# A change to a kernel

A Trainium2 kernel in raw Bass. Each change is traced through the code before it is run; then its result is given, and at the end why.

## The inputs

From the reference program:

~~~python
D_MODEL = 1024
BATCH = 1
SEQ = 512
DEPTH = 1
MIX_W = D_MODEL
HEAD_DIM = 64
ATTN_W = MIX_W // 2
N_ATTN_HEADS = ATTN_W // HEAD_DIM
N_KV_HEADS = 2
KV_W = N_KV_HEADS * HEAD_DIM
WINDOW = 128
BLOCK = 128
RET_W = MIX_W - ATTN_W
N_RET_HEADS = 4
RET_HEAD_DIM = RET_W // N_RET_HEADS
RET_CHUNK = 128
IN_W = ATTN_W + 2 * KV_W + 4 * RET_W
D_FF = 2816
CONV_WIDTH = 3
RMS_EPS = 1e-6
GN_EPS = 1e-6
MASK_VALUE = -1e30
DA_HEADS = 8
DA_V_DIM = 2 * HEAD_DIM
NSA_HEADS = 16
NSA_GROUPS = 2
NSA_HPG = NSA_HEADS // NSA_GROUPS
CMP_BLOCK = 32
CMP_STRIDE = 16
CMP_HIDDEN = 256
SLC_BLOCK = 64
SLC_TOPN = 16
WIN = 512
Q_BLOCK = 128
SLC_Q_BLOCK = 64
ROPE_THETA = 10000.0
EPS = 1e-6
NEG_INF = -1e30
FORCE_SCORE = 1e9
DA_QK_W = DA_HEADS * 2 * HEAD_DIM
DA_V_W = DA_HEADS * DA_V_DIM
NSA_Q_W = NSA_HEADS * HEAD_DIM
NSA_KV_W = NSA_GROUPS * HEAD_DIM
NSA_GATE_W = 3 * NSA_HEADS
IN_WIDTHS = (DA_QK_W, DA_QK_W, DA_V_W, NSA_Q_W) + (NSA_KV_W,) * 6 + (NSA_GATE_W, D_MODEL, D_MODEL)
def setup_inputs(seed=0):
    out = dict(first_inputs(seed))
    for name, value in second_inputs(seed + 1).items():
        if name != "x":
            out[name + "_2"] = value
    return out
def setup_inputs(seed=0):
    import zlib
    import numpy as np
    out = dict(_drawn_inputs(seed))
    spreads = {}
    factors = {'mix_post_norm': 3.039,
     'ffn_pre_norm': 3.095,
     'conv_b': 5.607,
     'ffn_post_norm': 4.585,
     'ffn1_norm_2': 4.334,
     'mix_norm_2': 2.907,
     'da_head_norm_2': 16.144,
     'cmp_pos_2': 7.091,
     'ffn2_norm_2': 4.927}
    for name, (base, spread) in spreads.items():
        noise = np.random.default_rng([zlib.crc32(name.encode()), seed]).standard_normal(out[name].shape)
        drawn = base * np.exp(spread * noise) if base else spread * noise
        out[name] = __import__('jax').numpy.asarray(drawn.astype(out[name].dtype))
    for name, factor in factors.items():
        out[name] = (out[name] * factor).astype(out[name].dtype)
    return out
~~~

## The kernel

This version passes the check below. Parts that the changes do not touch are left out, as marked.

~~~python
from contextlib import ExitStack
import numpy as np
import concourse.bass as bass
from concourse import mybir
F32 = mybir.dt.float32
F32R = mybir.dt.float32r
BF16 = mybir.dt.bfloat16
ACT = mybir.ActivationFunctionType
ALU = mybir.AluOpType
AX = mybir.AxisListType
P = 128
SEQ = 512
# ... lines 13 to 25 left out
HD = 64
# ... lines 27 to 83 left out
def program(nc, t, out, stop=None):
# ... lines 85 to 90 left out
    with ExitStack() as ctx:
        def sb(name, shape, dt=F32):
            return ctx.enter_context(nc.sbuf_tensor(name, shape, dt))
        def sem(name):
            return ctx.enter_context(nc.semaphore(name))
# ... lines 96 to 108 left out
        lam_pr = sb("lam_pr", [P, 2, HD])
# ... lines 110 to 167 left out
        lam_in = at("lam_in", 60, [P, 2, 2, HD])
# ... lines 169 to 183 left out
        qkd = at("qkd", 0, [P, 16, SEQ])
# ... lines 185 to 190 left out
        Kh = at("Kh", 40, [P, 2, 2, SEQ], F32R)
# ... lines 192 to 196 left out
        w2k = at("w2k", 32, [P, 2, 2, HD])
        w2v = at("w2v", 33, [P, 2, HD])
# ... lines 199 to 202 left out
        kcv = at("kcv", 88, [P, 2, SEQ])
        cA = at("cA", 68, [P, 2, 16, 62])
        hid = at("hid", 64, [P, 2, 2, 62])
        hid4 = at("hid4", 65, [P, 2, 2, 4, 32])
        kraw = at("kraw", 8, [P, 2, SEQ])
        ksw = at("ksw", 36, [P, 2, 2, SEQ])
        swp_n = at("swp_n", 12, [P, 2, SEQ])
        ksl = at("ksl", 76, [P, 2, 2, SEQ], F32R)
        ksh = at("ksh", 84, [P, 2, 2, SEQ], F32R)
        gates = at("gates", 96, [P, TT, 48])
        cst = at("cst", 97.25, [P, 2, 3, 32])
        kcb = at("kcb", 96.75, [P, 2, 2, 32])
        CS = [at("CS0", 67.75, [P, 32, 32]), at("CS1", 52, [P, 32, 32])]
        CAh = at("CAh", 32, [P, 2, 2, SEQ], F32R)
        CAl = at("CAl", 40, [P, 2, 2, SEQ], F32R)
        PU = at("PU", 64, [P, 2, 1280])
        AUh = at("AUh", 48, [P, 1280], F32R)
        AUl = at("AUl", 53, [P, 1280], F32R)
        QSn = at("QSn", 58, [P, 2, SEQ], F32R)
        olo = at("olo", 62, [P, SEQ])
        gst = [at("gst0", 0, [P, SEQ]), at("gst1", 2, [P, SEQ])]
        ring = at("ring", 0, [P, 4, SEQ])
        mrg = [at("mrg0", 16, [P, 4, SEQ]), at("mrg1", 64, [P, 4, SEQ])]
        mtmp = at("mtmp", 72, [P, SEQ])
        HT2h = at("HT2h", 76, [P, KT, SEQ], F32R)
        HT2l = at("HT2l", 32, [P, KT, SEQ], F32R)
        y_dram = nc.dram_tensor("y_dram", [TT, P, D], F32, kind="Internal").ap()
        g_dram = nc.dram_tensor("g_dram", [16, P, SEQ], F32, kind="Internal").ap()
        def qn(c):
            return qn_half[c // 4][:, c % 4, :]
        def qnr(c):
            return qnr_half[c // 4][:, c % 4, :]
        def mrg_tile(c):
            return mrg[c // 4][:, c % 4, :]
        UNIT = [(3, 0, 0), (2, 1, 0), (0, 1, 384), (1, 2, 0)]
        HALVES = [n for n in range(32) if n % 8 != 7]
        HALF_AT = {s: 4 + n for n, s in enumerate(HALVES)}
        SCORE_AT = {3: 0, 2: 512, 0: 896, 1: 1024}
        TURN_USE = ((0, 0), (1, 2))
        ps = [ctx.enter_context(nc.psum_tensor(f"ps{b}", [P, 512], F32)) for b in range(8)]
        in_x = [sem(f"in_x{tt}") for tt in range(TT)]
        in_c = sem("in_c")
        in_rope = sem("in_rope")
        in_post = sem("in_post")
        in_gain = sem("in_gain")
        in_pos = sem("in_pos")
        in_cw = sem("in_cw")
        w_raw = [sem(f"w_raw{s}") for s in range(SLOTS)]
        w_hi = sem("w_hi")
        w_lo = sem("w_lo")
        w_used = sem("w_used")
        t_done = sem("t_done")
        free = [sem(f"free{b}") for b in range(8)]
        full = [sem(f"full{b}") for b in range(8)]
        boot = sem("boot")
        boot2 = sem("boot2")
        boot3 = sem("boot3")
        x_ready = sem("x_ready")
        n_sq = sem("n_sq")
        r_sum = sem("r_sum")
        r_std = sem("r_std")
        xn_ready = sem("xn_ready")
        ht_hi = sem("ht_hi")
        roped = sem("roped")
        swapped = [sem(f"swapped{u}") for u in range(2)]
        post_used = sem("post_used")
        r_sq = sem("r_sq")
        l_max = sem("l_max")
        l_prob = sem("l_prob")
        l_hi = sem("l_hi")
        l_low = sem("l_low")
        l_done = sem("l_done")
        ct_hi = sem("ct_hi")
        ct_lo = sem("ct_lo")
        gn_mv = sem("gn_mv")
        gn_sd = sem("gn_sd")
        gn_rs = sem("gn_rs")
        cat_ret = sem("cat_ret")
        staged = sem("staged")
        st_hi = sem("st_hi")
# ... lines 283 to 288 stand in the diff
        qk_hi = sem("qk_hi")
        ks_f = sem("ks_f")
        ks_hi = sem("ks_hi")
        ks_lo = sem("ks_lo")
        vs_hi = sem("vs_hi")
        in_c2 = sem("in_c2")
        hid_v = sem("hid_v")
        kcb_zero = sem("kcb_zero")
        u_ready = sem("u_ready")
        g_ready = sem("g_ready")
        y_ready = sem("y_ready")
        u_max = sem("u_max")
        u_gate = sem("u_gate")
        u_prob = sem("u_prob")
        u_hi = sem("u_hi")
        o_low = sem("o_low")
        ca_hi = sem("ca_hi")
        vc_hi = sem("vc_hi")
        vc_zero = sem("vc_zero")
        yn_hi = sem("yn_hi")
        yn_lo = sem("yn_lo")
        mt_f = sem("mt_f")
        mt_hi = sem("mt_hi")
        mt_lo = sem("mt_lo")
        yd_out = sem("yd_out")
        yd_in = sem("yd_in")
        in_cwv = sem("in_cwv")
        g_out = [sem(f"g_out{u}") for u in range(2)]
        g_in = [sem(f"g_in{u}") for u in range(4)]
        g_sig = sem("g_sig")
        y_hi = sem("y_hi")
        y_lo = sem("y_lo")
        da_sq = sem("da_sq")
        da_ss = sem("da_ss")
        da_sd = sem("da_sd")
        da_fin = sem("da_fin")
        cm_a = sem("cm_a")
        cm_s = sem("cm_s")
        cm_e = sem("cm_e")
        cm_p = sem("cm_p")
        f_out = sem("f_out")
        s_out = sem("s_out")
        LOCAL = [(0, 0, 0, 0), (0, 128, 128, 1), (1, 0, 384, 2), (1, 256, 640, 3)]
        TOTAL = 32
        TWIN_AT = {CHUNK0["vda"] + 4: (0,), CHUNK0["vda"] + 7: (1,), CHUNK0["nsf"]: (2, 3), CHUNK0["nsf"] + 1: (4, 5),
                   CHUNK0["nsf"] + 2: (6, 7)}
        HIGH_AT = (2, 6, 10, 18, 26)
        LOW_AT = (6, 10, 14, 22, 30)
        def qk_parts(head):
# ... lines 338 to 343 stand in the diff
            return 8 + t - t // 9 - 1 if t % 9 and t < 27 else None
        GAIN = [gpre0, gpre, gpre, gpre, gpre4]
        BEFORE = {1: ("out1", KT), 2: ("down1", FT), 3: ("down2", FT), 4: ("out2", KT)}
        AFTER = ["qa", "up1", "up2", "rope_dq", "up3"]
        def exists(t):
            return 0 <= t < TOTAL
        def width(t):
            return (t % 4 + 1) * P
        def span(it, scale, const, size):
            return slice(it * scale + const, it * scale + const + size)
        def four(a):
            return a.rearrange("p (k n) -> p k n", k=4)
        def bank_t(tt, half):
            return 2 * tt + half
        SWAP0 = {"rope_r": 0, "rope_dq": 8, "rope_dk": 16, "nsf": 24, "rope_q": 26}
        def swap_parts(n):
            return [(64, 0, 64), (0, 64, 64)] if n < 8 else [(32, 0, 32), (0, 32, 32), (96, 64, 32), (64, 96, 32)]
        def swap_done(n):
            return 16 * sum(len(swap_parts(j)) for j in range(n % 2, n + 1, 2))
        block = ctx.enter_context(nc.Block())
        @block.sync
        def _(sp):
            for tt in range(TT):
                sp.dma_start(X[:, tt, :], t["x"][tt * P:(tt + 1) * P, :]).then_inc(in_x[tt], 16)
            w = t["w_all"]
            for n in range(SLOTS):
                sp.dma_start(raw[:, n, :], w[n]).then_inc(w_raw[n], 16)
            def swap(stage, c, bank, use, src, dst):
                n = SWAP0[stage] + c
                sp.wait_ge(free[bank], FREED[stage][bank] + use + 1)
                at_least(sp, roped, n - 1)
                for a, b, size in swap_parts(n):
                    sp.dma_start(dst[b:b + size, :], src[a:a + size, :]).then_inc(swapped[n % 2], 16)
            def swaps(m):
                c = m - CHUNK0["rope_r"]
                if 0 <= c < 8 and on("rope_r"):
                    swap("rope_r", c, 6 + c % 2, c // 2, qkr[:, c, :], swp_r[:, c % 2, :])
                for stage, src, tile0, dst in (("rope_dq", qkd, 0, swp_d), ("rope_dk", qkd, 8, swp_d)):
                    c = m - CHUNK0[stage]
                    if 0 <= c < 8 and on(stage):
                        swap(stage, c, c % 4, c // 4, src[:, tile0 + c, :], dst[:, c % 2, :])
                c = m - CHUNK0["rope_q"]
                if 0 <= c < 8:
                    swap("rope_q", c, 6 + c % 2, c // 2, qn(c), qnr(c))
# ... lines 388 to 394 stand in the diff
                            sp.dma_start(Kh[other, u, comp, :].bitcast(F32), Kh[own, u, comp, :].bitcast(F32)).then_inc(k_twin, 16)
                if m == CHUNK0["nsf"] + 3 and on("nsf"):
                    for c in range(2):
                        swap("nsf", c, 7, 2 + c, kraw[:, c, :], swp_n[:, c, :])
                if m == CHUNK0["nst"] + 2 and on("cmp"):
                    for tt in range(TT):
                        sp.wait_ge(da_fin, tt + 1)
                        sp.dma_start(y_dram[tt], YD[:, tt, :]).then_inc(yd_out, 16)
                if m == CHUNK0["rope_q"] + 1 and on("cmp"):
                    sp.wait_ge(yd_out, 16 * TT)
                    sp.dma_start(cw1v[:].rearrange("p j n -> p (j n)"), t["cw1"][1]).then_inc(in_cwv, 16)
                c = m - CHUNK0["nsa"]
                if 0 <= c < 16:
                    sp.wait_ge(free[7], FREED["nsa"][7] + c + 1)
                    sp.dma_start(g_dram[c], gst[c % 2][:]).then_inc(g_out[c % 2], 16)
            for n in range(SLOTS, n_chunks):
                sp.wait_ge(w_used, n - SLOTS + 1)
                sp.dma_start(raw[:, n % SLOTS, :], w[n]).then_inc(w_raw[n % SLOTS], 16)
                swaps(n - SLOTS)
            if stop is None:
                for tt in range(TT):
                    sp.wait_ge(f_out, tt + 1)
                    sp.dma_start(out[tt * P:(tt + 1) * P, :], XN[:, tt, :]).then_inc(s_out, 16)
                sp.wait_ge(s_out, TT * 16)
            else:
                k = sum(4 for s in ("out1", "down1", "down2", "out2") if on(s))
                sp.wait_ge(x_ready, k)
                sp.dma_start(out.rearrange("(t p) d -> p t d", p=P), X[:]).then_inc(s_out, 16)
                sp.wait_ge(s_out, 16)
        @block.gpsimd
        def _(pl):
            def everywhere(v):
                return v.rearrange("(a n) -> a n", a=1).broadcast_to((P, v.shape[0]))
            def load(dst, src, s):
                pl.dma_start(dst, src).then_inc(s, 16)
            load(gains[:], t["gains"], in_c)
            load(ident[:], t["c_ident"], in_c)
            load(gpre0[:], everywhere(t["g_pre"][0]), in_gain)
            load(cos[:], t["c_cos_r"], in_c2)
            load(sin[:], t["c_sin_r"], in_c2)
            load(masks_f[:], t["c_masks"], in_c2)
            load(sinks[:], everywhere(t["attn_sinks"]), in_c2)
            load(lam_in[:].rearrange("p a b d -> p (a b d)"), everywhere(t["da_lambda"]), in_c2)
            load(decay[:], t["c_decay"], in_c2)
            load(conv[:], t["conv"], in_c2)
            load(cmask[:], t["c_cmask"], in_c2)
            load(cvalid[:], t["c_cvalid"], in_c2)
            if on("local"):
                pl.wait_ge(roped, 8)
                load(cos[:], t["c_cos_n"], in_rope)
                load(sin[:], t["c_sin_n"], in_rope)
                pl.wait_ge(l_prob, 8)
                load(gpost[:], everywhere(t["mix_post"]), in_post)
            if on("ret"):
                def gated(h):
                    one = slice(h * P, (h + 1) * P)
                    pl.wait_ge(free[4 + h % 2], FREED["ret"][4 + h % 2] + h // 2 + 1)
                    pool.tensor_tensor(CAT[:, :, one], CAT[:, :, one], sg[:, :, one], ALU.mult).then_inc(cat_ret, 1)
                for b in (1, 3, 5, 7):
                    pl.wait_ge(free[b], FREED["ret"][b])
                for h in range(4):
                    gated(h)
                load(gpre[:], everywhere(t["g_pre"][1]), in_gain)
            if on("out1"):
                pl.wait_ge(post_used, 1)
                load(gpost[:], everywhere(t["ffn_post"]), in_post)
            for i in (2, 3):
                pl.wait_ge(xn_ready, 4 * i)
                load(gpre[:], everywhere(t["g_pre"][i]), in_gain)
            if on("da"):
# ... lines 465 to 485 stand in the diff
                pl.wait_ge(roped, 8 + 16)
                for m in range(2):
                    other = slice(HD * (1 - m), HD * (1 - m) + HD)
                    for u in range(2):
                        last = pool.memset(Kl[other, u, m, :].bitcast(F32), 0.0)
                last.then_inc(st_zero, 1)
                qk_low(0, 0)
                v_low(0, 0)
                qk_low(0, 1)
                for head in range(2, 8):
                    qk_low(0, head)
                    v_low(0, head - 1)
                v_low(0, 7)
                if on("cmp"):
                    pool.drain()
                    load(posT[:], t["posT"], in_pos)
                    load(cw1k[:].rearrange("p j n -> p (j n)"), t["cw1"][0], in_cw)
                pl.wait_ge(full[6], FILLED["da"][6] + TOTAL)
                load(cos[:], t["c_cos_n"], in_rope)
                load(sin[:], t["c_sin_n"], in_rope)
            if on("cmp"):
                def inputs(kv):
                    pl.wait_ge(free[7], FREED["nsf"][7] + kv + 1)
                    for jp in range(2):
                        for g in range(2):
                            h = slice(64 * g, 64 * g + 64)
                            src = kcv[h, kv, :].rearrange("p (n r a) -> p r n a", r=8, a=2)
                            pool.drain()
                            for part in range(2):
                                x = src[:, :, part:part + N_CMP, jp]
                                pz = posT[h, kv, 16 * part:16 * part + 16].rearrange("p (j a) -> p j a", a=2)[:, :, jp:jp + 1].broadcast_to((64, 8, N_CMP))
                                last = pool.tensor_tensor(cA[64 * jp:64 * jp + 64, kv, 8 * part:8 * part + 8, g * 31:(g + 1) * 31], x, pz, ALU.add)
                    last.then_inc(cm_a, 1)
                pl.wait_ge(in_pos, 16)
                inputs(0)
                load(w2k[:], t["w2k"], in_cw)
                load(w2v[:], t["w2v"], in_cw)
                inputs(1)
            if on("nsa"):
                def queries(h):
                    u = h % 2
                    own, other = slice(HD * u, HD * u + HD), slice(HD * (1 - u), HD * (1 - u) + HD)
                    x = qnr(h // 2)[own, :]
                    pool.drain()
                    pool.tensor_copy(QSn[own, u, :], x)
                    pool.drain()
                    pool.tensor_tensor(QSn[other, u, :], x, QSn[own, u, :], ALU.subtract).then_inc(staged, 1)
                    pool.drain()
                def weigh(s):
                    pl.wait_ge(u_gate, s + 1)
                    for i, b, o in UNIT:
                        p = PU[:, (s + 1) % 2, SCORE_AT[i]:SCORE_AT[i] + (i + 1) * P]
                        last = pool.tensor_scalar(p, p, ugg[:, s % 2, i:i + 1], None, ALU.mult)
                    last.then_inc(u_prob, 1)
                pl.wait_ge(roped, 27)
                pl.wait_ge(full[1], FILLED["cmp"][1] + 1)
                queries(0)
                queries(1)
                weigh(0)
                for s in range(32):
                    if s < 31:
                        weigh(s + 1)
                    h = s // 2 + 2
                    if s % 2 == 0 and h < 16:
                        if h % 2 == 0:
                            pl.wait_ge(roped, 26 + h // 2 + 1)
                        pl.wait_ge(full[2], FILLED["nsa"][2] + s + 2)
                        queries(h)
                pl.wait_ge(full[6], FILLED["nsa"][6] + 16)
                for u in range(2):
                    pl.wait_ge(g_out[u], 16 * 8)
                for j in range(4):
                    pl.dma_start(ring[:, j, :], g_dram[8 + j]).then_inc(g_in[j], 16)
                pl.wait_ge(free[6], FREED["nsa"][6] + 16)
                for tt in range(TT):
                    pl.dma_start(YD[:, tt, :], y_dram[tt]).then_inc(yd_in, 16)
                load(gpost[:], everywhere(t["final"]), in_post)
                load(gpre4[:], everywhere(t["g_pre"][4]), in_gain)
                for j in range(4, 16):
                    c = j - 4
                    stage, c = ("pns", c) if c < 8 else ("pda", c - 8)
                    pl.wait_ge(free[c % 4], FREED[stage][c % 4] + c // 4 + 1)
                    pl.dma_start(ring[:, j % 4, :], g_dram[(8 + j) % 16]).then_inc(g_in[j % 4], 16)
        @block.tensor
        def _(pe):
# ... lines 571 to 687 left out
            def scores(t):
# ... lines 689 to 691 left out
                if i == 0:
                    pe.wait_ge(st_lo, qk_parts(t // 4) + 4)
                    pe.wait_ge(k_twin, 32 * (t // 4) + 32)
                for m in range(2):
# ... lines 696 to 698 left out
                    tensor.matmul(dst, Qst[:, u, m, q], Kh[:, u, m, 0:w], start=True, stop=False)
# ... lines 700 to 708 left out
            def values(t):
# ... lines 710 to 712 left out
                if t % 4 == 0:
                    pe.wait_ge(st_lo, v_parts(t // 4))
# ... lines 715 to 757 left out
            if on("local"):
# ... lines 759 to 772 left out
                def local_turn(h):
                    x = PL[:, h % 2, :]
                    def turned(dst, i, own):
                        a = LOCAL[i][2] + (P if own and i else 0)
# ... lines 777 to 903 left out
            if on("cmp"):
# ... lines 905 to 924 left out
                def cmp_vals():
                    pe.wait_ge(hid_v, 1)
                    bank_free("cmp", 1, 1)
                    for g in range(2):
                        for ht in range(2):
                            last = tensor.matmul(ps[1][:, g * HD:(g + 1) * HD], hid4[:, ht, g, :, :].rearrange("p a n -> p (a n)"), w2v[:, ht, :],
# ... lines 931 to 1096 left out
        def _(ac):
            def split(k, it=0):
# ... lines 1099 to 1102 left out
                scalar.copy(Wh[:, s, :], raw[:, s, :]).then_inc(w_hi, 1)
# ... lines 1104 to 1116 left out
            def to_ht(stage, dst, gain=None):
                for k in range(KT):
                    filled(stage, k)
                    if gain is None:
                        scalar.copy(dst[:, k, :], ps[k][:]).then_inc(ht_hi, 1)
# ... lines 1122 to 1132 left out
            def high_tile(i, tt):
                q = slice(tt * P, (tt + 1) * P)
                for half in range(2):
                    b = bank_t(tt, half)
                    filled(NORMS[i], b)
                    scalar.copy(HTh[:, 4 * half:4 * half + 4, q], four(ps[b][:])).then_inc(ht_hi, 1)
# ... lines 1139 to 1183 left out
                                  accum_out=ss[:, b:b + 1]).then_inc(r_sq, 1)
            def product_root(i, tt):
                ac.wait_ge(r_sum, 4 * (i - 1) + tt + 1)
                scalar.activation(pstd[:, tt:tt + 1], pstd[:, tt:tt + 1], ACT.Sqrt, scale=1.0 / D, bias=eps[:]).then_inc(r_std, 1)
            def up_conv(stage, i):
                for n in range(2 * FT):
                    c, it = n % 4, n // 4
                    if n == 2 * FT - 4:
                        first_high(stage, i)
                    split(CHUNK0[stage] + n + LEAD)
                    tile = n // 2 if c % 2 == 0 else FT + n // 2
                    if c % 2 == 0:
                        ac.wait_ge(y_ready, n // 2 + 1)
                    chunk_done(stage, n)
                    scalar.activation(U[:, c, :], ps[c][:], ACT.Identity, scale=conv[:, tile, 2:3], bias=conv[:, tile, 3:4]).then_inc(u_ready, 1)
                    if c % 2:
                        ac.wait_ge(free[c - 1], it + (FREED[stage][c - 1] + 1))
                        scalar.activation(GU[:, c // 2, :], U[:, c - 1, :], ACT.Gelu_apprx_tanh).then_inc(g_ready, 1)
            def up_swiglu(stage, i):
                for n in range(2 * FT):
                    c, it = n % 4, n // 4
                    if n == 2 * FT - 4:
                        first_high(stage, i)
                    split(CHUNK0[stage] + n + LEAD)
                    if c % 2 == 0:
                        at_least(ac, free[c + 1], it + FREED[stage][c + 1])
                        chunk_done(stage, n)
                        scalar.activation(GU[:, c // 2, :], ps[c][:], ACT.Silu).then_inc(free[c], 1)
            def first_high(stage, i):
                if i == 1:
                    ac.wait_ge(y_ready, Y_LEAD + 2)
                else:
                    ac.wait_ge(free[1], FREED[stage][1] + 2)
                    ac.wait_ge(free[3], FREED[stage][3] + 1)
                for k in range(Y_LEAD):
                    scalar.copy(Yh[:, k, :], Y[:, k, :]).then_inc(y_hi, 1)
            def down(stage, i):
                if i == 1:
                    ac.wait_ge(y_ready, FT + 2)
                else:
                    for b in (1, 3):
                        ac.wait_ge(free[b], FREED[stage][b])
                for c in range(FT - TAIL + 1):
                    k = c + Y_LEAD
                    at_least(ac, w_used, CHUNK0[stage] + k - Y_SLOTS + 1)
                    scalar.copy(Yh[:, k % Y_SLOTS, :], Y[:, k, :]).then_inc(y_hi, 1)
                    split(CHUNK0[stage] + c + LEAD)
            def exps(t):
                w = width(t)
                u = t % 2
                for m in range(2):
                    b = 2 * u + m
                    ac.wait_ge(mx_done, 2 * t + m + 1)
                    scalar.activation(Pb2[:, u, m, 0:w], ps[b][:, 0:w], ACT.Exp, bias=nmx[:, u, m:m + 1],
                                      accum_out=rs[:, u, m:m + 1]).then_inc(free[b], 1)
            def high(t):
                w = width(t)
                u = t % 2
                filled("da", 4 + u, t // 2)
                at_least(ac, full[6], FILLED["da"][6] + t - 1)
                scalar.copy(ATdh[:, u, 0, 0:w], ps[4 + u][:, 0:w]).then_inc(at_hi, 1)
            def da_out(t):
                filled("da", 6, t)
                scalar.activation(YD[:, t % 4, span(0, 2 * P, t // 4 * P, P)], ps[6][:, 0:P], ACT.Copy,
                                  scale=rr[:, t % STEPS, 0:1]).then_inc(free[6], 1)
            def nsf_out(c):
                chunk_done("nsf", c)
                if c >= 2:
                    ac.wait_ge(st_lo, qk_parts((4, 7)[c - 2]) + 4)
                dst = kcv[:, c, :] if c < 2 else kraw[:, c - 2, :]
                scalar.copy(dst, ps[7][:]).then_inc(free[7], 1)
            def attention():
                exps(0)
                v_high(0)
                exps(1)
                qk_high(1)
                for t in range(TOTAL):
                    if nsf_ends(t) is not None:
                        nsf_out(nsf_ends(t))
                    if exists(t - 2):
# ... lines 1264 to 1273 stand in the diff
                        q_high(head, 0)
                    if t % 4 == 3 and head < 8:
                        q_high(head, 1)
                    if t % 4 == 0 and t:
                        v_high(t // 4)
                    if t in HIGH_AT:
# ... lines 1280 to 1296 stand in the diff
                u = head % 2
                if head == 0:
                    ac.wait_ge(free[6], FREED["da"][6])
                scalar.copy(Vst[:, u, 0, :].rearrange("p (t n) -> p t n", t=TT), vd[:, :, head * P:head * P + P]).then_inc(st_hi, 1)
            ac.wait_ge(boot, 1)
            scalar.activation(std[:, 0:1], eps[:], ACT.Sqrt)
            scalar.drain()
            squares(0, 0)
            squares(0, 1)
            split(0)
            high_tile(0, 0)
            squares(0, 2)
            high_tile(0, 1)
            squares(0, 3)
            split(1)
            high_tile(0, 2)
            split(2)
            high_tile(0, 3)
            split(3)
            split(4)
            for c in range(4):
                split(CHUNK0["qa"] + c + LEAD)
                chunk_done("qa", c)
                for m in range(2):
                    own = slice(HD * m, HD * m + HD)
                    last = scalar.activation(qa[c // 2][own, 2 * (c % 2) + m, :], ps[c][own, :], ACT.Copy, scale=HD ** -0.5)
                last.then_inc(qk_hi, 1)
            split(CHUNK0["kva"] + LEAD)
            chunk_done("kva", 0)
            for kv in range(2):
                for half in range(2):
                    last = scalar.copy(kah[64 * half:64 * half + 64, kv, :], ps[0][64 * kv:64 * kv + 64, :])
            last.then_inc(qk_hi, 1)
            split(CHUNK0["kva"] + 1 + LEAD)
            chunk_done("kva", 1)
            scalar.copy(vhla[:, :, :, 0:HD], ps[1][:].rearrange("p (t g d) -> p t g d", t=TT, g=2)).then_inc(qk_hi, 1)
            ac.wait_ge(boot2, 1)
            scalar.activation(lam_e[:], lam_s[:], ACT.Exp).then_inc(boot3, 1)
            if on("local"):
                def rope_out(c):
                    split(CHUNK0["rope_r"] + c + LEAD)
                    chunk_done("rope_r", c)
                    scalar.copy(qkr[:, c, :], ps[6 + c % 2][:]).then_inc(free[6 + c % 2], 1)
                def local_exps(h):
                    u = h % 2
                    ac.wait_ge(l_max, h + 1)
                    scalar.activation(lsk[:, u, :], lmx[:, u, :], ACT.Exp, bias=sinks[:, h:h + 1])
                    for b, o, p, i in LOCAL:
                        w = P if i == 0 else 2 * P
                        last = scalar.activation(PL[:, u, p:p + w], ps[b][:, o:o + w], ACT.Exp, bias=lmx[:, u, i:i + 1],
                                                 accum_out=lsum[:, u, i:i + 1])
                        if i % 2:
                            last.then_inc(free[b], 1)
                def local_high(h):
                    filled("local", 2, h)
                    if h:
                        ac.wait_ge(full[4 + (h - 1) % 2], FILLED["local"][4 + (h - 1) % 2] + (h - 1) // 2 + 1)
                    scalar.copy(ALh[:, 0:512], ps[2][:]).then_inc(l_hi, 1)
                    filled("local", 3, h)
                    scalar.copy(ALh[:, 512:896], ps[3][:, 0:384]).then_inc(l_hi, 1)
                def local_low_rows(h):
                    b = 4 + h % 2
                    filled("local", b, h // 2)
                    if h:
                        ac.wait_ge(l_done, h)
                    scalar.copy(llo[HD:P, :], ps[b][HD:P, :]).then_inc(l_low, 1)
                rope_out(0)
                local_exps(0)
                rope_out(1)
                local_exps(1)
                for h in range(8):
                    local_high(h)
                    if h:
                        local_low_rows(h - 1)
                    if h < 6:
                        local_exps(h + 2)
                        rope_out(h + 2)
                local_low_rows(7)
            if on("vg"):
                splits_t("vg")
# ... lines 1377 to 1379 left out
            if on("ret"):
# ... lines 1381 to 1383 left out
                def ret_high(h):
                    filled("cat", 6 + h % 2, h // 2)
                    scalar.copy(HTh[:, 4 + h, :], ps[6 + h % 2][:]).then_inc(ht_hi, 1)
                chunk_done("vg", KT - 1)
                ac.wait_ge(l_done, 8)
                for k in range(4):
                    scalar.copy(HTh[:, k, :], CATT[:, k, :]).then_inc(ht_hi, 1)
# ... lines 1391 to 1406 left out
            if on("rope_dq"):
                rope("rope_dq", 2, qkd, 0, HD ** -0.5)
                rope("rope_dk", 2, qkd, 8)
            if on("vda"):
# ... lines 1411 to 1415 left out
                for tt in range(TT):
                    bank_done("vda", tt, 1)
                    scalar.copy(vd[:, tt, 512:], ps[bank_t(tt, 1)][:]).then_inc(free[bank_t(tt, 1)], 1)
# ... lines 1419 to 1427 left out
            if on("nst"):
                split(CHUNK0["nst"] + 1 + LEAD)
                chunk_done("nst", 2)
                for tt in range(TT):
                    for m in range(2):
                        scalar.copy(vhl[m][:, tt, :, 0:HD], ps[tt][:, m * P:(m + 1) * P].rearrange("p (g d) -> p g d", g=2))
# ... lines 1434 to 1436 left out
            if on("cmp"):
# ... lines 1438 to 1441 left out
                def cmp_keys():
                    filled("cmp", 0, 1)
                    ac.wait_ge(kcb_zero, 1)
                    for u in range(2):
                        h = slice(HD * u, HD * u + HD)
                        last = scalar.copy(kcb[h, :, u, 0:N_CMP], ps[0][h, 0:2 * N_CMP].rearrange("p (g n) -> p g n", g=2))
                    last.then_inc(free[0], 1)
                def query(c):
                    chunk_done("rope_q", c)
                    scalar.activation(qn(c), ps[6 + c % 2][:], ACT.Copy, scale=HD ** -0.5).then_inc(free[6 + c % 2], 1)
# ... lines 1452 to 1454 left out
                def cmp_high(g):
                    for f in range(2):
                        filled("cmpa", 2 + g + f, TURN_USE[g][f])
                        scalar.copy(CAh[:, g, f, :], ps[2 + g + f][:]).then_inc(ca_hi, 1)
                for c in range(8):
                    query(c)
                    split(CHUNK0["rope_q"] + c + LEAD)
                    if c == 1:
                        ac.wait_ge(cm_a, 2)
                        ac.wait_ge(ks_f, 1)
                        scalar.copy(ksh[:].rearrange("p a g n -> p (a g n)"), ksw[:].rearrange("p a g n -> p (a g n)")).then_inc(ks_hi, 1)
# ... lines 1466 to 1471 left out
                    if c == 6:
                        filled("cmp", 1, 1)
                        ac.wait_ge(vc_zero, 1)
                        for a in range(4):
                            q = slice(32 * a, 32 * a + 32)
                            last = scalar.copy(vcz[q, :, a, 0:HD], ps[1][q, 0:2 * HD].rearrange("p (g d) -> p g d", g=2))
# ... lines 1478 to 1480 left out
            if on("nsa"):
# ... lines 1482 to 1489 left out
                def unit_high(s):
                    filled("nsa", 3, s)
                    scalar.copy(AUh[:, 0:512], ps[3][:]).then_inc(u_hi, 1)
                    filled("nsa", 4, s)
                    scalar.copy(AUh[:, 512:1024], ps[4][:]).then_inc(u_hi, 1)
                    filled("nsa", 5, s)
                    scalar.copy(AUh[:, 1024:1280], ps[5][:, 0:256]).then_inc(u_hi, 1)
                def head_low(h):
# ... lines 1498 to 1500 left out
                    scalar.copy(olo[HD:P, :], ps[6][HD:P, :]).then_inc(o_low, 1)
# ... lines 1502 to 1515 left out
            if on("pns"):
# ... lines 1517 to 1524 left out
                for k in range(KT):
# ... lines 1526 to 1528 left out
                    scalar.copy(HTh[:, k, :], qnr(k)).then_inc(yn_hi, 1)
# ... lines 1530 to 1536 left out
                for c in range(8):
                    split(CHUNK0["pda"] + c + LEAD)
                    sigmoid(8 + c)
                    if c:
                        ac.wait_ge(mt_f, c)
                        scalar.copy(HTh[:, c - 1, :], mrg_tile(c - 1)).then_inc(mt_hi, 1)
                ac.wait_ge(mt_f, 8)
                scalar.copy(HTh[:, 7, :], mrg_tile(7)).then_inc(mt_hi, 1)
# ... lines 1545 to 1551 left out
        def _(ve):
# ... lines 1553 to 1729 left out
            def low(t):
                w = width(t)
                u = t % 2
                ve.wait_ge(at_hi, t + 1)
# ... lines 1734 to 1764 left out
            for c in range(4):
                split(CHUNK0["qa"] + c + LEAD)
                ve.wait_ge(qk_hi, c + 1)
                for m in range(2):
                    own, other = slice(HD * m, HD * m + HD), slice(HD * (1 - m), HD * (1 - m) + HD)
                    head = qa[c // 2][:, 2 * (c % 2) + m, :]
                    last = vector.scalar_tensor_tensor(out=head[other, :], in0=ps[c][own, :], scalar=HD ** -0.5, in1=head[own, :],
# ... lines 1772 to 1782 left out
            vector.tensor_tensor(vhla[:, :, :, HD:P], ps[1][:].rearrange("p (t g d) -> p t g d", t=TT, g=2), vhla[:, :, :, 0:HD],
# ... lines 1784 to 1797 left out
            if on("local"):
# ... lines 1799 to 1829 left out
                def local_sum(h):
                    ve.wait_ge(l_low, h + 1)
                    own = slice(HD * (h % 2), HD * (h % 2) + HD)
                    last = vector.tensor_tensor(CATT[own, h // 2, :], ps[4 + h % 2][0:HD, :], llo[HD:P, :], ALU.add)
# ... lines 1834 to 1915 left out
            if on("rope_dq"):
                ve.wait_ge(in_rope, 32)
                rope("rope_dq", qkd, qkd, swp_d)
                rope("rope_dk", qkd, qkd, swp_d, 8)
# ... lines 1920 to 1951 left out
            if on("nst"):
                for tt in range(TT):
                    ve.wait_ge(vs_hi, tt + 1)
                    for m in range(2):
                        last = vector.tensor_tensor(vhl[m][:, tt, :, HD:P], ps[tt][:, m * P:(m + 1) * P].rearrange("p (g d) -> p g d", g=2),
                                                    vhl[m][:, tt, :, 0:HD], ALU.subtract)
# ... lines 1958 to 1961 left out
            if on("cmp"):
# ... lines 1963 to 2011 left out
                for c in range(8):
# ... lines 2013 to 2032 left out
                    if c == 6:
                        ve.wait_ge(vc_hi, 1)
                        for a in range(4):
                            q = slice(32 * a, 32 * a + 32)
                            last = vector.tensor_tensor(vcz[q, :, a, HD:P], ps[1][q, 0:2 * HD].rearrange("p (g d) -> p g d", g=2), vcz[q, :, a, 0:HD],
# ... lines 2038 to 2041 left out
            if on("nsa"):
# ... lines 2043 to 2060 left out
                def head_sum(h):
                    ve.wait_ge(o_low, h + 1)
                    own = slice(HD * (h % 2), HD * (h % 2) + HD)
                    vector.tensor_tensor(qnr(h // 2)[own, :], ps[6][0:HD, :], olo[HD:P, :], ALU.add).then_inc(free[6], 1)
# ... lines 2065 to 2226 left out
def laid_out(inp):
# ... lines 2228 to 2243 left out
    w2 = inp["cmp_w2_2"][0].reshape(2, 2, P, HD).transpose(2, 0, 1, 3)
# ... lines 2245 to 2258 left out
~~~

## The check

Each version is built for the chip and then run in the instruction-level simulator with its race detector on. The run must end, and the outputs must be finite and agree with the reference within bounds. A version can fail by a data race, a semaphore race, a deadlock, NaN or inf, wrong values, a read of memory that it has not written, or a refusal by the build. The simulator fills memory that was never written with NaN and refuses most reads of bytes that still belong to an earlier tile.

## Change 1, to the kernel above

~~~diff
--- before.py
+++ after.py
@@ -283,6 +283,7 @@
         st_zero = sem("st_zero")
         st_lo = sem("st_lo")
         k_twin = sem("k_twin")
+        k_hi = sem("k_hi")
         mx_done = sem("mx_done")
         a_ready = sem("a_ready")
         at_hi = sem("at_hi")
@@ -338,6 +339,10 @@
             return (0, 5)[head] if head < 2 else 5 * head - 1
         def v_parts(head):
             return min(9 + 5 * head, 40) if head else 5
+        def q_parts(head):
+            return (0, 3)[head] if head < 2 else 3 * head - 1
+        def v_casts(head):
+            return min(5 + 3 * head, 24) if head else 3
         def nsf_ends(t):
             return t // 9 if t % 9 == 0 and t // 9 < 4 else None
         def nsf_step(t):
@@ -388,7 +393,7 @@
                 if m in TWIN_AT and on("da"):
                     for head in TWIN_AT[m]:
                         u = head % 2
-                        sp.wait_ge(st_hi, qk_parts(head) + 2)
+                        sp.wait_ge(k_hi, 2 * head + 2)
                         for comp in range(2):
                             own = slice(HD * comp, HD * comp + HD)
                             other = slice(HD * (1 - comp), HD * (1 - comp) + HD)
@@ -465,21 +470,27 @@
                 def qk_low(it, head):
                     u = head % 2
                     k = qkd[:, span(it, 2, 8 + head, 1), :].rearrange("p a n -> p (a n)")
+                    if head >= 2:
+                        pl.wait_ge(at_hi, 4 * (head - 2) + 2)
                     for m in range(2):
                         own = slice(HD * m, HD * m + HD)
                         pool.drain()
-                        pl.wait_ge(st_hi, qk_parts(head) + m + 1)
+                        pool.tensor_copy(Kh[own, u, m, :], k[own, :])
+                        pool.drain().then_inc(k_hi, 1)
+                    for m in range(2):
+                        own = slice(HD * m, HD * m + HD)
+                        pool.drain()
                         pool.tensor_tensor(Kl[own, u, m, :], k[own, :], Kh[own, u, m, :], ALU.subtract).then_inc(st_lo, 1)
                     q = qkd[:, span(it, 2, head, 1), :].rearrange("p a n -> p (a n)")
                     for m in range(2):
                         own, other = slice(HD * m, HD * m + HD), slice(HD * (1 - m), HD * (1 - m) + HD)
                         pool.drain()
-                        pl.wait_ge(st_hi, qk_parts(head) + m + 3)
+                        pl.wait_ge(st_hi, q_parts(head) + m + 1)
                         pool.tensor_tensor(Qst[other, u, m, :], q[own, :], Qst[own, u, m, :], ALU.subtract).then_inc(st_lo, 1)
                 def v_low(it, head):
                     u = head % 2
                     pool.drain()
-                    pl.wait_ge(st_hi, v_parts(head))
+                    pl.wait_ge(st_hi, v_casts(head))
                     by_tile = lambda a: a.rearrange("p (t n) -> p t n", t=TT)
                     pool.tensor_tensor(by_tile(Vst[:, u, 1, :]), vd[:, :, span(it, 2 * P, head * P, P)],
                                        by_tile(Vst[:, u, 0, :]), ALU.subtract).then_inc(st_lo, 1)
@@ -1264,10 +1275,6 @@
                         da_out(t - 2)
                     high(t)
                     head = t // 4 + 2
-                    if t % 4 == 1 and head < 8:
-                        k_high(head, 0)
-                    if t % 4 == 2 and head < 8:
-                        k_high(head, 1)
                     if exists(t + 2):
                         exps(t + 2)
                     if t % 4 == 2 and head < 8:
@@ -1280,17 +1287,11 @@
                         split(CHUNK0["vda"] + 7 + HIGH_AT.index(t) + LEAD)
                 da_out(TOTAL - 2)
                 da_out(TOTAL - 1)
-            def k_high(head, m):
-                u = head % 2
-                own = slice(HD * m, HD * m + HD)
-                scalar.copy(Kh[own, u, m, :], qkd[own, 8 + head, :]).then_inc(st_hi, 1)
             def q_high(head, m):
                 u = head % 2
                 own = slice(HD * m, HD * m + HD)
                 scalar.copy(Qst[own, u, m, :], qkd[own, head, :]).then_inc(st_hi, 1)
             def qk_high(head):
-                k_high(head, 0)
-                k_high(head, 1)
                 q_high(head, 0)
                 q_high(head, 1)
             def v_high(head):
~~~

### Trace

**Step 1. The hunks in order.**
- Hunk 1 adds semaphore `k_hi`.
- Hunk 2 adds the count functions `q_parts` and `v_casts` for `st_hi`.
- Hunk 3: the sync queue's twin copy of `Kh` (own half to other half, increments `k_twin`) now waits `k_hi >= 2*head+2`, where it waited `st_hi >= qk_parts(head)+2`.
- Hunk 4: Pool's `qk_low` waits on `at_hi` for head >= 2, writes `Kh[own,u,m,:]`, increments `k_hi` on a drain, then writes `Kl`. The Q and V parts wait on renumbered `st_hi`.
- Hunk 5 removes ScalarE's `k_high` at t%4==1 and t%4==2.
- Hunk 6 removes `k_high` and its two calls in `qk_high`.

**Step 2. `st_hi` numbering.** ScalarE now posts q0 (1,2), v0 (3) and q1 (4,5). Then t=2 and t=3 give q2 (6,7), t=4 gives v1 (8), and t=6 and t=7 give q3 (9,10).
- `q_parts`: 0, 3, then 3*2-1=5, so q2 waits 6 and 7. Head 7: 20, waits 21 and 22.
- `v_casts`: 3, 8, 11, ..., v6 = 23, v7 = min(26,24) = 24. The last posts are v6 at t=24 (23) and v7 at t=28 (24).

All agree. The placement of `qk_high(0)` is left out; the counts need it before `v_high(0)`.

**Step 3. `st_lo` and `k_hi` numbering.** `qk_low` still posts four to `st_lo` and `v_low` one: 4, 5, 9, 13, 14, 18. PE's `qk_parts(t // 4) + 4` gives 4, 9, 13, 18, which match. `k_hi` gets two per head in head order, so `2 * head + 2` means exactly that both casts of that head are done.

**Step 4. Is the new copy legal and complete when signalled?** `pool.tensor_copy(Kh[own, u, m, :], k[own, :])` runs SBUF to SBUF, fp32 to F32R, 64 partitions by 512. The form matches `QSn`, written by Pool and not in PSUM. The increment sits on `pool.drain()`; the Trainium skill's PSUM page says drain waits for the engine to go fully idle and may carry a barrier's increment. `Kl` reads `Kh` after a drain, on the same partitions. The source `qkd` tile 8+head is complete by `pl.wait_ge(roped, 8 + 16)`. Earlier users of bytes 40 to 48 KiB are in omitted lines, so heads 0 and 1 cannot be fully closed; nothing printed conflicts.

**Step 5. Does Pool overwrite `Kh` while head-2's scores still read it?** For head 2 the wait is `at_hi >= 2`, which is `high(1)`. The old cast of m=0 also ran right after `high(1)`. For that to be safe, `scores(3)` must precede the transposes of t=1 on PE, which means `scores(t+2)` comes before turn(t). PE's loop is left out, but this is the order the old m=0 cast needs. The m=1 cast moves from after `high(2)` to after `high(1)`, yet `scores(3)` covers both m. The `Kh` and `Kl` overwrites therefore hold. Middle trip: head 5 waits 14, `high(13)`, behind `scores(15)`. Last: head 7 waits 22, `high(21)`, behind `scores(23)`.

**Step 6. Cycles.** At t=18 ScalarE's `nsf_out(2)` waits for `qk_low(4)`, needing `at_hi` 10 and q4 from t=11; both are earlier. At t=27 `nsf_out(3)` needs head 7: `at_hi` 22 and q at t=23, again earlier. Sync at `vda`+7 waits `k_hi` 4. Pool gets there after `v_low(0,0)`, needing `v_high(0)` after `exps(0)`, which needs only head 0's twin, issued at `vda`+4. No cycle appears.

**Step 7. The removed wait on the twin path: what else did it order?** PE waits `pe.wait_ge(k_twin, 32 * (t // 4) + 32)` on one shared semaphore. For head h to be meant, head h+1's two DMAs must not be issued until PE has passed head h's wait. The DMA page warns that two DMAs in flight on one semaphore can fill each other's count, and that completion is not FIFO per issuing engine.

Heads 0 and 1: head 1's DMAs need `k_hi` 4, behind `v_low(0,0)`, `st_hi` 3, `v_high(0)`, `exps(0)` and `scores(0)`, so PE has already passed 32. This pair stays ordered.

**Step 8. Heads 1 and 2.** PE waits `k_twin >= 64` in `scores(4)`. By step 5's order that stands before turn(2) and after turn(1). Before the change, head 2's DMAs waited `st_hi >= 11`, the cast `k_high(2,1)` at t=2, after `high(2)`, after turn(2), after `scores(4)`. Head 2 could not post until 64 had been seen.

After the change they wait `k_hi >= 6`. Pool reaches that from `at_hi >= 2`, i.e. `high(1)`, and from q1's casts, made before the loop. `high(1)` proves only turn(1) and `scores(3)`. Sync's other gate at chunk `nsf` is `w_used`; `nsf_ends(0)` is 0, so that chunk is finished around the start of the loop. Nothing printed puts `scores(4)`'s wait first.

**Step 9. Heads 2 and 3, where the DMAs are adjacent.** `TWIN_AT` at `nsf` is `(2, 3)`. Head 2's DMAs go out, then sync waits `k_hi >= 8`. Pool's path is `v_low(0,1)` (`st_hi` 8, `v_high(1)` at t=4), then `at_hi >= 6`, `high(5)`, behind `scores(7)`. PE's wait for 96 is in `scores(8)`, before turn(6). The old gate, `st_hi >= 16`, was `k_high(3,1)` at t=6, after `high(6)`, so behind `scores(8)`. Now head 3's 32 increments may join head 2's while `k_twin` climbs from 64, and 96 can be met by a mixture. Sync never waits for head 2's DMAs to land.

**Step 10. Later pairs.** Head 5 follows head 4 at `nsf`+1: `k_hi` 12 needs `high(13)`, while the wait for 160 is in `scores(16)`, before turn(14). Head 7 against head 6: `high(21)` against `scores(24)` before turn(22). The same one-step gap repeats.

**Step 11. Weighing.** The casts, counts, overwrites and waits for progress hold on the printed lines. The fault is the lost order between PE's `k_twin` wait for one head and the next head's DMA increments. Moving the second K cast from t%4==2 to behind `high` of t%4==1 drops exactly the step that supplied it. Timing may hide wrong values, but a detector that follows ordering should report the semaphore. The remaining doubt is PE's omitted loop: if scores ran three steps ahead the order would survive. The forecast is a semaphore race on `k_twin`, met before any wrong value.

Verdict before the run: it fails with a semaphore race (chance of passing: 17 in 100).

### Result

The version failed with a semaphore race.

~~~text
SemaphoreRace: SP (I-658) increments semaphore 165:k_twin from 64 to 80 and is not ordered after PE (I-7752)'s wait for it >= 64, which can be met by SP (I-653) (incremented it to 48), SP (I-654) (incremented it to 64) and also by SP (I-654) (incremented it to 64) and this update: on hardware the wait may pass after either.
~~~

## Trying a fix

Step 8 found it: I-653 and I-654 are head 1's twin DMAs, I-658 is head 2's, and I-7752 is PE's wait for 64. The repair must order each later head's DMAs behind the previous head's wait; `at_hi` from `high(4 * head - 6)` does, without another semaphore.

~~~diff
--- before.py
+++ after.py
@@ -395,4 +395,6 @@
                         u = head % 2
                         sp.wait_ge(k_hi, 2 * head + 2)
+                        if head >= 2:
+                            sp.wait_ge(at_hi, 4 * (head - 2) + 3)
                         for comp in range(2):
                             own = slice(HD * comp, HD * comp + HD)
~~~

Head 2 now waits for `high(2)`, head 3 for `high(6)` and head 7 for `high(22)`, the same points that ordered the old m=1 cast. The casts stay on Pool. The extra waits should not close a cycle, because the old sync queue waited for those points too. PE's loop is left out, so its order is inferred. A second fault in the new Pool accesses of `Kh` could still show later in the run. Chance of passing: 88 in 100.

The patched version passed the check.

The run confirms that the race is gone and that the added wait closes no cycle; the patched version was not run on a chip. The patch cures the fault. Pool keeps the earlier K casts, but from head 2 on their twin copies again wait one `high` step longer, so that overlap is given up. The try said that the repair must order the later DMAs behind the previous head's wait; that is too strict. A wait on the sync queue for the previous head's full `k_twin` count, before the next head's DMAs, would also do. Pool's own wait on `at_hi` in `qk_low` is another place to mend, at the price of later casts. PE's order remains inferred from left-out lines.

## Why change 1 failed

The DMA page gives the rule: two DMAs in flight on one semaphore can fill each other's count. The next head's twin increments must therefore be ordered behind PE's wait for the previous head, or behind the increments that this wait counts. The sync queue never waits on `k_twin`, so only the first order was there. Before the change `k_high(head, 1)` ran on ScalarE after `high(4 * head - 6)`, and `scores(4 * (head - 1))`, which holds PE's wait for the previous head, likely came earlier on PE. After the change `k_hi` stands only behind `high(4 * head - 7)`.

On a chip PE could pass 64 with part of head 1's `Kh` half not landed, so a chip can be harmed (not run).

The trace in hindsight. The forecast was right. Step 8 was the deciding step: its numbers recount and match the message. Step 7 is too strict where it says that head h+1's DMAs must not be issued until PE has passed head h's wait: an issue after head h's own increments had arrived would be safe too. Steps 5, 8, 9 and 10 rest on PE's left-out loop, where `scores(t+2)` before turn(t) was inferred from the old cast; the message and the repair fit it. Step 9's pair, heads 2 and 3 at 96, and step 10's pairs were not reported. The patched version closes them too: head 3's twin copies now wait for `at_hi` 7, `high(6)`, likely behind `scores(8)`, and those of heads 5 and 7 wait for 15 and 23, likely behind `scores(16)` and `scores(24)`. Step 4's doubt over earlier users of the `Kh` bytes was not reported either, and the patched version passes with that code unchanged.

To carry over. When the gate of a DMA moves to an earlier point, check not only the buffer reuse but whether the DMA's increments still come after the consumer's wait for the previous DMAs on the same counting semaphore, or after the increments that this wait counts.
